# Seven-product (Strassen–Winograd) down projection for three of the four feed-forward blocks, with the layer-norm tile split into helpers

A Trainium2 kernel in Tile, reviewed for correctness before it was run.

## The reference

~~~python
import math
import jax, jax.numpy as jnp
from jax import lax
import numpy as np
D_MODEL = 1024
BATCH = 1
SEQ = 512
DEPTH = 2
CHUNK = 64
N_EVEN = (DEPTH + 1) // 2
N_ODD = DEPTH // 2
D_FF = 2816
DEEPNORM_ALPHA = (2 * DEPTH) ** 0.25
DEEPNORM_BETA = (8 * DEPTH) ** -0.25
LN_EPS = 1e-5
NEG_INF = -1e30
ATT_HEAD_DIM = 64
ATT_WIDTH = 3 * D_MODEL // 4
ATT_HEADS = ATT_WIDTH // ATT_HEAD_DIM
N_PREV_CHUNKS = 8
N_BAND = N_PREV_CHUNKS + 1
REL_CLIP = 128
SSM_WIDTH = D_MODEL - ATT_WIDTH
SSM_GROUP = 16
SSM_GROUPS = SSM_WIDTH // SSM_GROUP
SSM_STATE = 64
DT_MIN = 1e-3
DT_MAX = 1e-1
POOL_WINDOWS = (2, 4, 8, 16)
POOL_WIDTH = D_MODEL // 2
POOL_GROUP = POOL_WIDTH // len(POOL_WINDOWS)
SGU_WIDTH = D_MODEL - POOL_WIDTH
SGU_CHUNK = 128
SGU_HEADS = 4
SGU_HEAD_DIM = SGU_WIDTH // SGU_HEADS
AB_IN = 3 * ATT_WIDTH + SSM_WIDTH
CD_IN = POOL_WIDTH + 2 * SGU_WIDTH
kernel_name = 'hybrid_chunk_causal_encoder'
def layer_norm(x, g, b):
    xf = x.astype(jnp.float32)
    mu = jnp.mean(xf, axis=-1, keepdims=True)
    var = jnp.mean(jnp.square(xf - mu), axis=-1, keepdims=True)
    y = (xf - mu) * lax.rsqrt(var + LN_EPS)
    return (y * g.astype(jnp.float32) + b.astype(jnp.float32)).astype(x.dtype)
def swiglu(x, w_gate, w_up, w_down):
    return (jax.nn.silu(x @ w_gate) * (x @ w_up)) @ w_down
def chunk_attention(q, k, v, rel_bias):
    bsz, seq, heads, dh = q.shape
    nc = seq // CHUNK
    q = q.reshape(bsz, nc, CHUNK, heads, dh)
    pad = ((0, 0), (N_PREV_CHUNKS, 0), (0, 0), (0, 0), (0, 0))
    kp = jnp.pad(k.reshape(bsz, nc, CHUNK, heads, dh), pad)
    vp = jnp.pad(v.reshape(bsz, nc, CHUNK, heads, dh), pad)
    scores = jnp.concatenate(
        [jnp.einsum('bnqhd,bnkhd->bnhqk', q, kp[:, j:j + nc],
                    preferred_element_type=jnp.float32) for j in range(N_BAND)],
        axis=-1)
    qi = np.arange(CHUNK)[:, None]
    km = np.arange(N_BAND * CHUNK)[None, :]
    rel = np.clip(N_PREV_CHUNKS * CHUNK + qi - km, -REL_CLIP, REL_CLIP) + REL_CLIP
    bias = rel_bias[:, rel].astype(jnp.float32)
    chunk_ok = (np.arange(nc)[:, None] - N_PREV_CHUNKS + np.arange(N_BAND)[None, :]) >= 0
    valid = jnp.asarray(np.repeat(chunk_ok, CHUNK, axis=1))
    scores = scores * (dh ** -0.5) + bias[None, None]
    scores = jnp.where(valid[None, :, None, None, :], scores, NEG_INF)
    p = jax.nn.softmax(scores, axis=-1).astype(v.dtype)
    out = jnp.einsum('bnhqk,bnkhd->bnqhd', p[..., :CHUNK], vp[:, 0:nc])
    for j in range(1, N_BAND):
        out = out + jnp.einsum('bnhqk,bnkhd->bnqhd',
                               p[..., j * CHUNK:(j + 1) * CHUNK], vp[:, j:j + nc])
    return out.reshape(bsz, seq, heads * dh)
def _complex_linear_combine(e1, e2):
    a1r, a1i, b1r, b1i = e1
    a2r, a2i, b2r, b2i = e2
    ar = a2r * a1r - a2i * a1i
    ai = a2r * a1i + a2i * a1r
    br = a2r * b1r - a2i * b1i + b2r
    bi = a2r * b1i + a2i * b1r + b2i
    return (ar, ai, br, bi)
def s5_mixer(u, a_re, a_im, log_dt, b_re, b_im, c_re, c_im, d, w_glu, b_glu):
    bsz, seq, width = u.shape
    uf = u.astype(jnp.float32)
    ug = uf.reshape(bsz, seq, SSM_GROUPS, SSM_GROUP)
    a_re = a_re.astype(jnp.float32)
    a_im = a_im.astype(jnp.float32)
    dt = jnp.exp(log_dt.astype(jnp.float32))[:, None]
    mag = jnp.exp(dt * a_re)
    ang = dt * a_im
    ab_re = mag * jnp.cos(ang)
    ab_im = mag * jnp.sin(ang)
    den = a_re * a_re + a_im * a_im
    nr = ab_re - 1.0
    ni = ab_im
    coef_re = (nr * a_re + ni * a_im) / den
    coef_im = (ni * a_re - nr * a_im) / den
    b_re = b_re.astype(jnp.float32)
    b_im = b_im.astype(jnp.float32)
    bb_re = coef_re[..., None] * b_re - coef_im[..., None] * b_im
    bb_im = coef_re[..., None] * b_im + coef_im[..., None] * b_re
    bu_re = jnp.einsum('blgh,gph->lbgp', ug, bb_re)
    bu_im = jnp.einsum('blgh,gph->lbgp', ug, bb_im)
    shape_a = (seq, 1, SSM_GROUPS, SSM_STATE)
    at_re = jnp.broadcast_to(ab_re[None, None], shape_a)
    at_im = jnp.broadcast_to(ab_im[None, None], shape_a)
    _, _, s_re, s_im = lax.associative_scan(
        _complex_linear_combine, (at_re, at_im, bu_re, bu_im), axis=0)
    y = (jnp.einsum('lbgp,ghp->blgh', s_re, c_re.astype(jnp.float32))
         - jnp.einsum('lbgp,ghp->blgh', s_im, c_im.astype(jnp.float32)))
    y = y.reshape(bsz, seq, width) + d.astype(jnp.float32) * uf
    g = jax.nn.gelu(y)
    out = g * jax.nn.sigmoid(g @ w_glu.astype(jnp.float32) + b_glu.astype(jnp.float32))
    return out.astype(u.dtype)
def pool_mixer(xc, pool_w, pool_scale):
    bsz, seq, width = xc.shape
    xf = xc.astype(jnp.float32)
    cs = jnp.concatenate([jnp.zeros((bsz, 1, width), jnp.float32),
                          jnp.cumsum(xf, axis=1)], axis=1)
    t = np.arange(seq)
    outs = []
    for g, w in enumerate(POOL_WINDOWS):
        sl = slice(g * POOL_GROUP, (g + 1) * POOL_GROUP)
        lo = np.maximum(t + 1 - w, 0)
        cnt = np.minimum(t + 1, w).astype(np.float32)
        mean = (cs[:, 1:, sl] - cs[:, lo, sl]) / jnp.asarray(cnt)[None, :, None]
        outs.append(mean - xf[..., sl])
    pooled = jnp.stack(outs, axis=2)
    y = jnp.einsum('blgc,gcd->blgd', pooled, pool_w.astype(jnp.float32))
    y = y.reshape(bsz, seq, width) * pool_scale.astype(jnp.float32)
    return y.astype(xc.dtype)
def sgu_mixer(z, ln_g, ln_b, w_s, b_s):
    u, v = jnp.split(z, 2, axis=-1)
    v = layer_norm(v, ln_g, ln_b)
    bsz, seq, width = v.shape
    n = seq // SGU_CHUNK
    v = v.reshape(bsz, n, SGU_CHUNK, SGU_HEADS, SGU_HEAD_DIM)
    mask = jnp.tril(jnp.ones((SGU_CHUNK, SGU_CHUNK), dtype=w_s.dtype))
    sv = jnp.einsum('hts,bnshc->bnthc', w_s * mask[None], v) + b_s.T[None, None, :, :, None]
    return u * sv.reshape(bsz, seq, width)
def setup_inputs(seed: int = 0) -> dict:
    key = jax.random.key(seed)
    ks = iter(jax.random.split(key, 40))
    def nrm(shape, scale):
        return jax.random.normal(next(ks), shape, jnp.float32) * scale
    ne, no = N_EVEN, N_ODD
    x = nrm((BATCH, SEQ, D_MODEL), 1.0)
    ln_g = 1.0 + nrm((DEPTH, 3, D_MODEL), 0.02)
    ln_b = nrm((DEPTH, 3, D_MODEL), 0.02)
    ffn_w_gate = nrm((DEPTH, 2, D_MODEL, D_FF), D_MODEL ** -0.5)
    ffn_w_up = nrm((DEPTH, 2, D_MODEL, D_FF), D_MODEL ** -0.5)
    ffn_w_down = nrm((DEPTH, 2, D_FF, D_MODEL), D_FF ** -0.5 * DEEPNORM_BETA)
    ab_w_in = nrm((ne, D_MODEL, AB_IN), D_MODEL ** -0.5)
    ab_w_out = nrm((ne, D_MODEL, D_MODEL), D_MODEL ** -0.5 * DEEPNORM_BETA)
    att_rel_bias = nrm((ne, ATT_HEADS, 2 * REL_CLIP + 1), 0.5)
    ssm_shape = (ne, SSM_GROUPS, SSM_STATE)
    ssm_a_re = -0.5 + nrm(ssm_shape, 0.01)
    ssm_a_im = math.pi * jnp.arange(SSM_STATE, dtype=jnp.float32)[None, None, :] + nrm(ssm_shape, 0.01)
    ssm_log_dt = jax.random.uniform(next(ks), (ne, SSM_GROUPS), jnp.float32,
                                    minval=math.log(DT_MIN), maxval=math.log(DT_MAX))
    ssm_b_re = nrm((ne, SSM_GROUPS, SSM_STATE, SSM_GROUP), SSM_GROUP ** -0.5)
    ssm_b_im = nrm((ne, SSM_GROUPS, SSM_STATE, SSM_GROUP), SSM_GROUP ** -0.5)
    ssm_c_re = nrm((ne, SSM_GROUPS, SSM_GROUP, SSM_STATE), SSM_STATE ** -0.5)
    ssm_c_im = nrm((ne, SSM_GROUPS, SSM_GROUP, SSM_STATE), SSM_STATE ** -0.5)
    ssm_d = nrm((ne, SSM_WIDTH), 1.0)
    ssm_w_glu = nrm((ne, SSM_WIDTH, SSM_WIDTH), SSM_WIDTH ** -0.5)
    ssm_b_glu = nrm((ne, SSM_WIDTH), 0.01)
    cd_w_in = nrm((no, D_MODEL, CD_IN), D_MODEL ** -0.5)
    cd_w_out = nrm((no, D_MODEL, D_MODEL), D_MODEL ** -0.5 * DEEPNORM_BETA)
    pool_w = nrm((no, len(POOL_WINDOWS), POOL_GROUP, POOL_GROUP), POOL_GROUP ** -0.5)
    pool_scale = 1.0 + nrm((no, POOL_WIDTH), 0.02)
    sgu_ln_g = 1.0 + nrm((no, SGU_WIDTH), 0.02)
    sgu_ln_b = nrm((no, SGU_WIDTH), 0.02)
    sgu_w_s = nrm((no, SGU_HEADS, SGU_CHUNK, SGU_CHUNK), 0.5 * SGU_CHUNK ** -0.5)
    sgu_b_s = 1.0 + nrm((no, SGU_HEADS, SGU_CHUNK), 0.01)
    return {'x': x, 'ln_g': ln_g, 'ln_b': ln_b,
            'ffn_w_gate': ffn_w_gate, 'ffn_w_up': ffn_w_up, 'ffn_w_down': ffn_w_down,
            'ab_w_in': ab_w_in, 'ab_w_out': ab_w_out, 'att_rel_bias': att_rel_bias,
            'ssm_a_re': ssm_a_re, 'ssm_a_im': ssm_a_im, 'ssm_log_dt': ssm_log_dt,
            'ssm_b_re': ssm_b_re, 'ssm_b_im': ssm_b_im, 'ssm_c_re': ssm_c_re,
            'ssm_c_im': ssm_c_im, 'ssm_d': ssm_d, 'ssm_w_glu': ssm_w_glu,
            'ssm_b_glu': ssm_b_glu, 'cd_w_in': cd_w_in, 'cd_w_out': cd_w_out,
            'pool_w': pool_w, 'pool_scale': pool_scale, 'sgu_ln_g': sgu_ln_g,
            'sgu_ln_b': sgu_ln_b, 'sgu_w_s': sgu_w_s, 'sgu_b_s': sgu_b_s}
def reference(x, ln_g, ln_b, ffn_w_gate, ffn_w_up, ffn_w_down, ab_w_in, ab_w_out,
              att_rel_bias, ssm_a_re, ssm_a_im, ssm_log_dt, ssm_b_re, ssm_b_im,
              ssm_c_re, ssm_c_im, ssm_d, ssm_w_glu, ssm_b_glu, cd_w_in, cd_w_out,
              pool_w, pool_scale, sgu_ln_g, sgu_ln_b, sgu_w_s, sgu_b_s):
    bsz, seq, _ = x.shape
    for l in range(DEPTH):
        x = layer_norm(DEEPNORM_ALPHA * x + 0.5 * swiglu(x, ffn_w_gate[l, 0], ffn_w_up[l, 0],
                                                         ffn_w_down[l, 0]),
                       ln_g[l, 0], ln_b[l, 0])
        i = l // 2
        if l % 2 == 0:
            h = x @ ab_w_in[i]
            hs = (bsz, seq, ATT_HEADS, ATT_HEAD_DIM)
            q = h[..., :ATT_WIDTH].reshape(hs)
            k = h[..., ATT_WIDTH:2 * ATT_WIDTH].reshape(hs)
            v = h[..., 2 * ATT_WIDTH:3 * ATT_WIDTH].reshape(hs)
            us = h[..., 3 * ATT_WIDTH:]
            ya = chunk_attention(q, k, v, att_rel_bias[i])
            yb = s5_mixer(us, ssm_a_re[i], ssm_a_im[i], ssm_log_dt[i], ssm_b_re[i],
                          ssm_b_im[i], ssm_c_re[i], ssm_c_im[i], ssm_d[i],
                          ssm_w_glu[i], ssm_b_glu[i])
            mix = jnp.concatenate([ya, yb], axis=-1) @ ab_w_out[i]
        else:
            h = x @ cd_w_in[i]
            yc = pool_mixer(h[..., :POOL_WIDTH], pool_w[i], pool_scale[i])
            yd = sgu_mixer(jax.nn.gelu(h[..., POOL_WIDTH:]), sgu_ln_g[i], sgu_ln_b[i],
                           sgu_w_s[i], sgu_b_s[i])
            mix = jnp.concatenate([yc, yd], axis=-1) @ cd_w_out[i]
        x = layer_norm(DEEPNORM_ALPHA * x + mix, ln_g[l, 1], ln_b[l, 1])
        x = layer_norm(DEEPNORM_ALPHA * x + 0.5 * swiglu(x, ffn_w_gate[l, 1], ffn_w_up[l, 1],
                                                         ffn_w_down[l, 1]),
                       ln_g[l, 2], ln_b[l, 2])
    return x
_first_inputs = setup_inputs
def setup_inputs(seed=0):
    import zlib
    import numpy as np
    out = dict(_first_inputs(seed))
    spreads = {}
    factors = {'att_rel_bias': 3.382,
     'ssm_a_re': 64.0,
     'ssm_a_im': 56.536,
     'ssm_log_dt': 55.592,
     'ssm_b_re': 64.0,
     'ssm_b_im': 64.0,
     'ssm_c_re': 64.0,
     'ssm_c_im': 64.0,
     'ssm_b_glu': 64.0,
     'pool_scale': 30.967,
     'sgu_ln_g': 64.0,
     'sgu_ln_b': 64.0,
     'sgu_b_s': 64.0}
    for name, (base, spread) in spreads.items():
        noise = np.random.default_rng([zlib.crc32(name.encode()), seed]).standard_normal(out[name].shape)
        drawn = base * np.exp(spread * noise) if base else spread * noise
        out[name] = __import__('jax').numpy.asarray(drawn.astype(out[name].dtype))
    for name, factor in factors.items():
        out[name] = (out[name] * factor).astype(out[name].dtype)
    return out
_narrow_inputs = setup_inputs
def setup_inputs(seed=0):
    out = dict(_narrow_inputs(seed))
    wider = {'ssm_b_glu': 3.35,
     'pool_scale': 5.93,
     'sgu_ln_g': 11.45,
     'sgu_ln_b': 11.64,
     'sgu_b_s': 8.83}
    for name, times in wider.items():
        mean = out[name].mean()
        out[name] = (mean + times * (out[name] - mean)).astype(out[name].dtype)
    return out
_drawn_inputs = setup_inputs
def setup_inputs(seed=0):
    import zlib
    import numpy as np
    out = dict(_drawn_inputs(seed))
    spreads = {}
    factors = {'ssm_w_glu': 3.489}
    for name, (base, spread) in spreads.items():
        noise = np.random.default_rng([zlib.crc32(name.encode()), seed]).standard_normal(out[name].shape)
        drawn = base * np.exp(spread * noise) if base else spread * noise
        out[name] = __import__('jax').numpy.asarray(drawn.astype(out[name].dtype))
    for name, factor in factors.items():
        out[name] = (out[name] * factor).astype(out[name].dtype)
    return out
~~~

## The kernel before

This version passed the check below.

Parts that the change does not touch are left out, as marked.

~~~python
import math
from contextlib import contextmanager
import concourse.bass as bass
import concourse.tile as tile
from concourse import mybir
from concourse.masks import make_identity
from concourse._compat import with_exitstack
F32 = mybir.dt.float32
F32R = mybir.dt.float32r
I32 = mybir.dt.int32
AF = mybir.ActivationFunctionType
ALU = mybir.AluOpType
P = 128
SEQ = 512
D = 1024
NT = SEQ // P
NK = D // P
DFF = 2816
NF = DFF // P
HEADS = 12
NPAIR = HEADS // 2
AW = 768
G = 16
GH = 16
SCH = 8
NC = SEQ // SCH
ALPHA = float(4 ** 0.25)
EPS = 1e-5
RAW = 4
LATE = 3
NEG = -1e30
GELU_C = math.sqrt(2.0 / math.pi)
QSLOTS = 9
S5STEPS = (0, 4, 2, 1, 1, 1, 1)
NSLOTS = 14
MAGIC = 12582912.0
# ... lines 37 to 42 left out
class Trunk:
    def __init__(self, ctx, tc):
        self.tc = tc
        self.nc = tc.nc
        self.const = ctx.enter_context(tc.tile_pool(name="const", bufs=1))
        self.ident = self.const.tile([P, P], F32, name="ident")
        make_identity(self.nc, self.ident)
        self.cst = self.const.tile([P, 2], F32, name="cst")
        self.nc.gpsimd.memset(self.cst[:, 0:1], -0.5)
        self.nc.gpsimd.memset(self.cst[:, 1:2], -1.0 / D)
        self.xp = ctx.enter_context(tc.tile_pool(name="xp", bufs=1))
        self.xh = self.xp.tile([P, NK, SEQ], F32R, name="xh")
        self.xl = self.xp.tile([P, NK, SEQ], F32R, name="xl")
        self.w = ctx.enter_context(tc.tile_pool(name="w", bufs=5))
        self.sm = ctx.enter_context(tc.tile_pool(name="sm", bufs=4))
        self.ps = ctx.enter_context(tc.tile_pool(name="psum", bufs=8, space=bass.MemoryType.PSUM))
        self.pending = []
        self.got, self.coming = [], []
        self.dram = ctx.enter_context(tc.tile_pool(name="dram", bufs=1, space=bass.MemoryType.DRAM))
    @contextmanager
    def as_written(self, *engines):
        ins = self.nc.cur_bb.bb.instructions
        last = ins[-1]
        yield
        start = next(k for k in reversed(range(len(ins))) if ins[k] is last) + 1
        info = mybir.DependencyInfo(mybir.DependencyClass.NoSync, mybir.DependencyReason.DATA)
        for e in engines:
            todo = [i for i in ins[start:] if i.engine == e]
            for a, b in zip(todo, todo[1:]):
                self.tc.add_manual_dep(b, a.name, info, reason="as_written")
    def bank(self):
        return self.ps.tile([P, 512], F32, tag="ps", name="ps")
    def split(self, src, hi, lo, scale=1.0):
        nc = self.nc
        nc.scalar.activation(out=hi, in_=src, func=AF.Copy, scale=scale)
        if isinstance(scale, float) and scale == 1.0:
            nc.vector.tensor_tensor(out=lo, in0=src, in1=hi.bitcast(F32), op=ALU.subtract)
        else:
            nc.vector.scalar_tensor_tensor(out=lo, in0=src, scalar=scale, in1=hi.bitcast(F32),
                                           op0=ALU.mult, op1=ALU.subtract)
    def load(self, ap, shape):
        if self.got:
            return self.got.pop(0)
        return self.halves(self.fetch(ap, shape), shape)
    def fetch(self, ap, shape):
        raw = self.w.tile([P] + shape, F32, tag="raw", name="raw", bufs=RAW)
        self.nc.sync.dma_start(raw, ap)
        return raw
    def halves(self, raw, shape):
        hi = self.w.tile([P] + shape, F32R, tag="whi", name="whi")
        lo = self.w.tile([P] + shape, F32R, tag="wlo", name="wlo")
        self.split(raw, hi, lo)
        return hi, lo
    def load_next(self):
        if self.coming:
            self.got, got = [], self.got
            got.append(self.load(*self.coming.pop(0)))
            self.got = got
    def mm3(self, ps, ah, al, bh, bl, start, stop):
        mm = self.nc.tensor.matmul
        mm(ps, ah, bh, start=start, stop=False)
        mm(ps, ah, bl, start=False, stop=False)
        mm(ps, al, bh, start=False, stop=stop)
    def to_xt(self, t, src):
        for h in range(2):
            p = self.bank()
            for j in range(4):
                k = 4 * h + j
                self.nc.tensor.transpose(p[:, j * P:(j + 1) * P], src[:, k * P:(k + 1) * P], self.ident)
            pv = p.rearrange("p (j c) -> p j c", j=4)
            self.split(pv, self.xh[:, 4 * h:4 * h + 4, t * P:(t + 1) * P],
                       self.xl[:, 4 * h:4 * h + 4, t * P:(t + 1) * P])
    def rstd(self, var, scale, eps):
        nc = self.nc
        v = self.sm.tile([P, 2], F32, name="rs")
        nc.gpsimd.tensor_scalar(out=v[:, 0:1], in0=var, scalar1=scale, scalar2=eps, op0=ALU.mult, op1=ALU.add)
        nc.gpsimd.tensor_tensor(out=v[:, 1:2], in0=v[:, 0:1], in1=self.cst[:, 0:1], op=ALU.pow)
        return v[:, 1:2]
    def ln_params(self, g_ap, b_ap):
        g = self.w.tile([P, D], F32, tag="raw", name="lng", bufs=RAW)
        b = self.w.tile([P, D], F32, tag="raw", name="lnb", bufs=RAW)
        self.nc.sync.dma_start(g, g_ap.partition_broadcast(P))
        self.nc.sync.dma_start(b, b_ap.partition_broadcast(P))
        return g, b
    def ln_tile(self, t, z, p0, p1, yscale, g, b, out=None, spill=None):
        nc = self.nc
        s = self.sm.tile([P, 6], F32, name="st")
        for h, p in enumerate((p0, p1)):
            zz = z[:, h * 512:(h + 1) * 512]
            nc.vector.scalar_tensor_tensor(out=zz, in0=p, scalar=yscale, in1=zz, op0=ALU.mult, op1=ALU.add,
                                           accum_out=s[:, h:h + 1])
        nmu = s[:, 2:3]
        nc.vector.scalar_tensor_tensor(out=nmu, in0=s[:, 0:1], scalar=s[:, 1:2], in1=self.cst[:, 1:2],
                                       op0=ALU.add, op1=ALU.mult)
        for h, p in enumerate((p0, p1)):
            nc.scalar.activation(out=p, in_=z[:, h * 512:(h + 1) * 512], func=AF.Square, bias=nmu,
                                 accum_out=s[:, 3 + h:4 + h])
        n = self.w.tile([P, D], F32, tag="zf", name="zf", bufs=2)
        nc.vector.scalar_tensor_tensor(out=n, in0=z, scalar=nmu, in1=g, op0=ALU.add, op1=ALU.mult)
        nc.gpsimd.tensor_tensor(out=s[:, 5:6], in0=s[:, 3:4], in1=s[:, 4:5], op=ALU.add)
        rs = self.rstd(s[:, 5:6], 1.0 / D, EPS)
        if out is not None:
            for h in range(2):
                c = slice(h * 512, h * 512 + 512)
                nc.vector.scalar_tensor_tensor(out=n[:, c], in0=n[:, c], scalar=rs, in1=b[:, c], op0=ALU.mult, op1=ALU.add)
                nc.sync.dma_start(out[:, c], n[:, c])
            return
        nc.vector.scalar_tensor_tensor(out=n, in0=n, scalar=rs, in1=b, op0=ALU.mult, op1=ALU.add)
        def finish():
            self.to_xt(t, n)
            if spill is not None:
                nc.scalar.activation(out=n, in_=n, func=AF.Copy, scale=ALPHA)
                nc.sync.dma_start(spill[t], n)
            else:
                nc.scalar.activation(out=z, in_=n, func=AF.Copy, scale=ALPHA)
        self.pending.append(finish)
    def flush(self, keep=0):
        while len(self.pending) > keep:
            self.pending.pop(0)()
    def cols(self, bks, stat, a=0, b=SEQ):
        for k in range(NK):
            for bk, f in bks:
                hi, lo = stat(k, f)
                self.mm3(bk[:, a:b], hi, lo, self.xh[:, k, a:b], self.xl[:, k, a:b], k == 0, k == NK - 1)
    def load_x(self, x, xt):
        raw = []
        for t in range(NT):
            self.nc.sync.dma_start(xt[t], x[t * P:(t + 1) * P])
            if t < 2:
                raw.append(self.fetch(*self.coming[t]))
        with self.as_written(mybir.EngineType.Activation, mybir.EngineType.DVE):
            for t in range(2):
                self.to_xt(t, xt[t])
                self.got.append(self.halves(raw[t], self.coming[t][1]))
        for t in range(2, NT):
            self.pending.append(lambda t=t: self.to_xt(t, xt[t]))
    def ffn(self, xt, wg, wu, wd, g_ap, b_ap, out=None, spill=None, fetch=None, side=None, res=4):
        nc, tc = self.nc, self.tc
        with tc.tile_pool(name="act", bufs=1, reuse_waits="tile") as ap, \
                tc.tile_pool(name="at", bufs=2, reuse_waits="tile") as at:
            late = LATE if side is not None else 0
            early = NF - 2 * late
            act = [ap.tile([P, 2, SEQ], F32R, name=f"act{f}") for f in range(early)]
            steps = iter(())
            with self.as_written(*([mybir.EngineType.PE] if late else [])):
                for fg in range(NF // 2):
                    if fg == 1 and late:
                        steps = side([ap.tile([P, 2048], F32R if i == LATE - 1 else F32, tag=f"late{i}", name=f"side{i}")
                                      for i in range(LATE)])
                    if fg and late:
                        for _ in zip(range(S5STEPS[fg - 1] if 2 * fg < early else 99), steps):
                            pass
                    if 2 * fg >= early:
                        a = ap.tile([P, 2, 2, SEQ], F32R, tag=f"late{fg - early // 2}", name="actl")
                        act += [a[:, 0], a[:, 1]]
                    bk, jobs = {}, []
                    for m, W in enumerate((wg, wu)):
                        Wv = W.rearrange("(k p) f -> p k f", p=P)
                        for f in range(2):
                            bk[m, f] = self.bank()
                        wt = [self.load(Wv[:, kh * 4:kh * 4 + 4, fg * 256:fg * 256 + 256], [4, 256]) for kh in range(2)]
                        jobs.append(([(bk[m, f], f) for f in range(2)],
                                     lambda k, f, wt=wt: [w[:, k % 4, f * P:f * P + P] for w in wt[k // 4]]))
                        if not self.pending:
                            self.cols(*jobs.pop())
                    if jobs:
                        for m in range(2):
                            self.cols(*jobs[m], 0, 256)
                            self.flush(0 if late else 1 - m)
                        for m in range(2):
                            self.cols(*jobs[m], 256, SEQ)
                    for f in range(2):
                        th = at.tile([P, SEQ], F32, name="th")
                        nc.scalar.activation(out=th, in_=bk[0, f], func=AF.Tanh, scale=0.5)
                        nc.vector.scalar_tensor_tensor(out=th, in0=th, scalar=1.0, in1=bk[0, f],
                                                       op0=ALU.add, op1=ALU.mult)
                        nc.vector.tensor_tensor(out=th, in0=th, in1=bk[1, f], op=ALU.mult)
                        self.split(th, act[fg * 2 + f][:, 0], act[fg * 2 + f][:, 1])
            if fetch is not None:
                xt = fetch()
            bk = [[self.bank() for _ in range(2)] for _ in range(NT)]
            def down(F, t, hi, lo, hs=(0, 1)):
                for h in hs:
                    self.mm3(bk[t][h], act[F][:, 0, t * P:t * P + P], act[F][:, 1, t * P:t * P + P],
                             hi[:, h * 512:h * 512 + 512], lo[:, h * 512:h * 512 + 512],
                             F == 0, F == NF - 1)
            for F in range(NF - res):
                hi, lo = self.load(wd[F * P:F * P + P], [D])
                for t in range(NT):
                    down(F, t, hi, lo)
            kept = [self.load(wd[F * P:F * P + P], [D]) for F in range(NF - res, NF)]
            g, b = self.ln_params(g_ap, b_ap)
            for t in range(NT):
                for h in range(2):
                    for r in range(res):
                        down(NF - res + r, t, *kept[r], hs=(h,))
                    self.flush(1)
                if t >= NT - 2:
                    self.load_next()
                self.ln_tile(t, xt[t], bk[t][0], bk[t][1], 0.25, g, b,
                             None if out is None else out[t * P:(t + 1) * P], spill)
    def out_proj(self, W, stat, order, get_z, g_ap, b_ap, spill=None):
        Wv = W.rearrange("(c p) d -> p c d", p=P)
        groups = [order[i:i + 2] for i in range(0, 8, 2)]
        res = {}
        ba = []
        def part(bk, t, c, h, hi, lo, i):
            sh, sl = stat[c]
            self.mm3(bk, sh[:, t * P:t * P + P], sl[:, t * P:t * P + P], hi, lo, i == 0, i == 7)
        def fetch(grp, h):
            raw = Wv[:, grp[0]:grp[1] + 1, h * 512:h * 512 + 512]
            return self.load(raw, [2, 512])
        nxt = fetch(groups[0], 0)
        yield
        for gi, grp in enumerate(groups):
            hi, lo = nxt
            if gi == 0:
                ba += [self.bank() for _ in range(NT)]
            for i, c in enumerate(grp):
                for t in range(NT):
                    part(ba[t], t, c, 0, hi[:, i], lo[:, i], gi * 2 + i)
                    if i == 1 and t == 0 and gi < 3:
                        nxt = fetch(groups[gi + 1], 0)
                    yield
        kept = [fetch(grp, 1) for grp in groups]
        g, b = self.ln_params(g_ap, b_ap)
        for t in range(NT):
            bb = self.bank()
            for gi, grp in enumerate(groups):
                hi, lo = kept[gi]
                for i, c in enumerate(grp):
                    part(bb, t, c, 1, hi[:, i], lo[:, i], gi * 2 + i)
                if gi == 1:
                    self.flush(1)
            if t >= NT - 2:
                self.load_next()
            self.ln_tile(t, get_z(t), ba[t], bb, 1.0, g, b, None, spill)
    def gelu2(self, y, out, tmp):
        nc = self.nc
        nc.scalar.activation(out=tmp, in_=y, func=AF.Square)
        nc.vector.tensor_scalar(out=tmp, in0=tmp, scalar1=0.044715, scalar2=1.0, op0=ALU.mult, op1=ALU.add)
        nc.vector.tensor_tensor(out=tmp, in0=tmp, in1=y, op=ALU.mult)
        nc.scalar.activation(out=tmp, in_=tmp, func=AF.Tanh, scale=GELU_C)
        nc.vector.scalar_tensor_tensor(out=out, in0=tmp, scalar=1.0, in1=y, op0=ALU.add, op1=ALU.mult)
    def vexp(self, x, xc, kf, p):
        nc = self.nc
        ts, stt = nc.vector.tensor_scalar, nc.vector.scalar_tensor_tensor
        ts(out=xc, in0=x, scalar1=-87.3, scalar2=88.0, op0=ALU.max, op1=ALU.min)
        ts(out=kf, in0=xc, scalar1=LOG2E, scalar2=MAGIC, op0=ALU.mult, op1=ALU.add)
        ts(out=kf, in0=kf, scalar1=MAGIC, scalar2=None, op0=ALU.subtract)
        stt(out=xc, in0=kf, scalar=-LN2_HI, in1=xc, op0=ALU.mult, op1=ALU.add)
        stt(out=xc, in0=kf, scalar=-LN2_LO, in1=xc, op0=ALU.mult, op1=ALU.add)
# ... lines 295 to 298 left out
        ts(out=kf.bitcast(I32), in0=kf, scalar1=127.0, scalar2=8388608.0, op0=ALU.add, op1=ALU.mult)
        nc.vector.tensor_tensor(out=p, in0=p, in1=kf, op=ALU.mult)
        return p
    def s5_prepare(self, pk_ap, slots):
        nc = self.nc
        c = self.const
        self.mag8 = c.tile([P, G], F32, name="mag8")
        self.bg = c.tile([P, 2], F32, name="bglu")
        self.s5d = {n: self.dram.tile([P, G * P], F32, name="s5" + n) for n in ("bh", "bl", "ch", "cl", "th", "tl")}
        self.s5r = [self.dram.tile([P, G * NC], F32, name=f"s5r{i}") for i in range(2)]
        self.us_d = self.dram.tile([SEQ, G * GH], F32, name="us_d")
        tt, ts, stt = nc.vector.tensor_tensor, nc.vector.tensor_scalar, nc.vector.scalar_tensor_tensor
        free = [[t, 0] for t in slots[:-1]]
        def take(*shape):
            n = math.prod(shape)
            for f in free:
                if f[1] + n <= 2048:
                    v = f[0][:, f[1]:f[1] + n]
                    f[1] += n
                    names = "abc"[:len(shape)]
                    return v if len(shape) == 1 else v.rearrange(
                        f"p ({' '.join(names)}) -> p {' '.join(names)}", **dict(zip(names, shape)))
            raise ValueError("no room")
        pk = take(3 * G + 4 * G * GH + G + 2)
        nc.sync.dma_start(pk, pk_ap)
        are, aim, ldt = (pk[:, i * G:(i + 1) * G] for i in range(3))
        bst, bsw, cst, csw = (pk[:, 3 * G + i * 256:3 * G + (i + 1) * 256].rearrange("p (g h) -> p g h", h=GH)
                              for i in range(4))
        dcol = pk[:, 3 * G + 1024:4 * G + 1024]
        ts(out=self.bg, in0=pk[:, 4 * G + 1024:], scalar1=0.5, scalar2=None, op0=ALU.mult)
        sgn = take(1)
        nc.gpsimd.memset(sgn[0:64], 1.0)
        nc.gpsimd.memset(sgn[64:128], -1.0)
        t1, t2 = take(G), take(G)
        def unit(cn, sn):
            tt(out=t1, in0=cn, in1=cn, op=ALU.mult)
            tt(out=t2, in0=sn, in1=sn, op=ALU.mult)
            tt(out=t1, in0=t1, in1=t2, op=ALU.add)
            ts(out=t1, in0=t1, scalar1=-0.5, scalar2=1.5, op0=ALU.mult, op1=ALU.add)
            tt(out=cn, in0=cn, in1=t1, op=ALU.mult)
            tt(out=sn, in0=sn, in1=t1, op=ALU.mult)
        dt = self.vexp(ldt, take(G), take(G), take(G))
        yield
        m = take(G)
        tt(out=m, in0=dt, in1=are, op=ALU.mult)
        mg = self.vexp(m, take(G), take(G), take(G))
        yield
        r, kf = take(G), take(G)
        tt(out=r, in0=dt, in1=aim, op=ALU.mult)
        ts(out=kf, in0=r, scalar1=1.0 / (2 * math.pi), scalar2=MAGIC, op0=ALU.mult, op1=ALU.add)
        ts(out=kf, in0=kf, scalar1=MAGIC, scalar2=None, op0=ALU.subtract)
        for cst_ in (TP1, TP2, TP3):
            stt(out=r, in0=kf, scalar=-cst_, in1=r, op0=ALU.mult, op1=ALU.add)
        ts(out=r, in0=r, scalar1=0.5, scalar2=None, op0=ALU.mult)
        x2, sh, ch, sn, cn = take(G), take(G), take(G), take(G), take(G)
        tt(out=x2, in0=r, in1=r, op=ALU.mult)
        def horner(out, coefs):
# ... lines 356 to 368 left out
        PR = take(G, SCH + 1)
        PI = take(G, SCH + 1)
# ... lines 371 to 390 left out
        RR = take(G, SCH)
        RI = take(G, SCH)
# ... lines 393 to 413 left out
        V = take(G, GH)
        W = take(G, GH)
        X = take(G, GH)
# ... lines 417 to 490 left out
    def mix_ab(self, W, Wout, rel, wglu, g_ap, b_ap, xspill, spill):
# ... lines 492 to 494 left out
        with tc.tile_pool(name="m1", bufs=1, reuse_waits="tile") as m1, \
                tc.tile_pool(name="m2", bufs=2, reuse_waits="tile") as m2:
            strips = []
            for i in range(2):
                s = m1.tile([P, 512], F32, name=f"strip{i}")
# ... lines 500 to 511 left out
            def values(r, tiles):
                if 2 * r not in vt:
                    for p in (2 * r, 2 * r + 1):
                        vt[p] = m1.tile([P, NT, 4, 64], F32R, tag="vy", name=f"v{p}", bufs=6)
# ... lines 516 to 528 left out
            def qk(p, out):
                for nm, sc in (("q", -0.125), ("k", 1.0)):
# ... lines 531 to 536 left out
                    h = m2.tile([P, SEQ], F32R, tag=nm + "h", name=nm + "h")
                    l = m2.tile([P, SEQ], F32R, tag=nm + "l", name=nm + "l")
# ... lines 539 to 542 left out
            def strip(n):
                s = strips[n % 2]
                rp = m2.tile([P, 256], F32, tag="rp", name="rp", bufs=1)
# ... lines 546 to 550 left out
            def scores(p, q_h, q_l, k_h, k_l, pr):
                pr += [m2.tile([P, 1280], F32, tag="pr", name="pr") for _ in range(2)]
                sums = [self.sm.tile([P, 4], F32, name="sums") for _ in range(2)]
                mx = [self.sm.tile([P, 4], F32, name="mx") for _ in range(2)]
# ... lines 555 to 588 left out
            def weigh(n, pr):
                p, h = n // 2, n % 2
                if h == 0:
                    yf[0] = m1.tile([P, SEQ], F32, tag="yf", name="yf")
                tmp = m1.tile([P, SEQ], F32, tag="ytmp", name="ytmp")
# ... lines 594 to 600 left out
                for parts in (((0, 0, 512),), ((1, 0, 384),), ((2, 0, 256), (3, 256, 128))):
                    if len(wait) == 2:
                        product(*wait.pop(0))
                    bk = self.bank()
                    n = 0
# ... lines 606 to 609 left out
                    ph = m2.tile([P, SEQ], F32R, tag="ph", name="ph")
                    pl = m2.tile([P, SEQ], F32R, tag="pl", name="pl")
                    self.split(bk[:, :n], ph[:, :n], pl[:, :n])
                    wait.append((parts, ph, pl))
                    yield
                product(*wait[0])
# ... lines 616 to 620 left out
                if h == 1:
                    y = m1.tile([P, 2, SEQ], F32R, tag="vy", name=f"y{p}", bufs=6)
# ... lines 623 to 625 left out
            def s5_in(tiles):
                hl = weights["us"]
                for t in tiles:
# ... lines 629 to 633 left out
                    ut = m1.tile([P, 256], F32, tag="tg", name="ut", bufs=2)
                    nc.scalar.activation(out=ut, in_=bk[:, 0:256], func=AF.Copy)
                    nc.sync.dma_start(self.us_d[t * P:(t + 1) * P], ut)
            def s5_u(uh, ul):
                zt = self.w.tile([P, SCH, P], F32, tag="zf", name="zt", bufs=2)
                z = m1.tile([P, 8, SCH, GH], F32, tag="sz", name="sz")
# ... lines 640 to 654 left out
            def s5_s():
                sh = m1.tile([P, G, NC], F32R, tag="ssh", name="ssh")
                sl = m1.tile([P, G, NC], F32R, tag="ssl", name="ssl")
# ... lines 658 to 660 left out
            def mats(name, gc, tags=None):
                out = []
                for i, x in enumerate("hl"):
                    if tags:
                        t = m1.tile([P, 4, P], F32R, tag=tags[i], name="st" + x)
                    else:
                        t = m2.tile([P, 4, P], F32R, tag="st" + x, name="st" + x)
# ... lines 668 to 671 left out
            def s5_state(j, uh, ul, sh, sl):
                gs = slice(8 * j, 8 * j + 8)
                rc = m1.tile([P, 512], F32, tag="rc", name="rc")
                rs = m1.tile([P, 512], F32, tag="rs", name="rs")
# ... lines 676 to 687 left out
                a, b, c = (m1.tile([P, 512], F32, tag="t" + x, name="t" + x) for x in "abc")
# ... lines 689 to 713 left out
            def s5_out(q, uh, ul, sh, sl, z):
                y = m1.tile([P, 512], F32, tag="tg", name="y5", bufs=2)
                t = m1.tile([P, 512], F32, tag="tc", name="t5")
# ... lines 717 to 731 left out
                yield
            def s5_turn(z, gth, banks):
                for q in range(2):
                    bk = self.bank()
# ... lines 736 to 742 left out
            def s5_glu(gh, gl, banks):
                hi, lo = weights["glu"]
                yh = m1.tile([P, 2, SEQ], F32R, tag="ssh", name="ybh")
                yl = m1.tile([P, 2, SEQ], F32R, tag="ssl", name="ybl")
                for j in range(2):
# ... lines 748 to 753 left out
                    th = m1.tile([P, 512], F32, tag="tg", name="th5", bufs=2)
# ... lines 755 to 777 left out
            u = [m1.tile([P, G, NC], F32R, tag=t, name=t) for t in ("uh", "ul")]
# ... lines 779 to 788 left out
            def get_z(t):
                z = m2.tile([P, D], F32, tag="pr", name="z")
# ... lines 791 to 794 left out
            def others(p):
# ... lines 796 to 803 left out
                if p == 2:
                    ys.append(m1.tile([P, SCH, P], F32, tag="sz", name="sz"))
# ... lines 806 to 810 left out
                if p == 4:
                    gth.extend(m1.tile([P, 2, SEQ], F32R, tag=t, name="g" + t) for t in ("uh", "ul"))
# ... lines 813 to 865 left out
    def mix_cd(self, W, Wout, pool_w, pool_s, ln2, wsT, b_s, xt, g_ap, b_ap):
# ... lines 867 to 869 left out
        PAD = 16
        with tc.tile_pool(name="n1", bufs=1, reuse_waits="tile") as n1, \
                tc.tile_pool(name="n2", bufs=2, reuse_waits="tile") as n2:
            lgb = n1.tile([P, 2, 512], F32, name="lgb")
            nc.sync.dma_start(lgb, ln2.partition_broadcast(P))
            bsb = n1.tile([P, 4, P], F32, name="bsb")
            nc.sync.dma_start(bsb, b_s.partition_broadcast(P))
            psc = n1.tile([P, 4], F32, name="psc")
            nc.sync.dma_start(psc, pool_s)
            wsr = n1.tile([P, 4, P], F32, name="wsr")
# ... lines 880 to 882 left out
            wsh = n1.tile([P, 4, P], F32R, name="wsh")
            wsl = n1.tile([P, 4, P], F32R, name="wsl")
            self.split(wsr, wsh, wsl)
            pwr = n1.tile([P, 4, P], F32, name="pwr")
            nc.sync.dma_start(pwr, pool_w.rearrange("g c d -> c g d"))
            pwh = n1.tile([P, 4, P], F32R, name="pwh")
            pwl = n1.tile([P, 4, P], F32R, name="pwl")
            self.split(pwr, pwh, pwl)
            inv = n1.tile([P, PAD], F32, name="inv")
            for i in range(PAD):
                nc.gpsimd.memset(inv[:, i:i + 1], 1.0 / (i + 1))
            pad = [n1.tile([P, PAD + SEQ], F32, name=f"pad{i}") for i in range(3)]
# ... lines 895 to 905 left out
            vh = [n1.tile([P, 512], F32R, name=f"vh{t}") for t in range(NT)]
            vl = [n1.tile([P, 512], F32R, name=f"vl{t}") for t in range(NT)]
            for t in range(NT):
                v = n2.tile([P, 512], F32, tag="v", name="v")
                tmp = n2.tile([P, 512], F32, tag="vt", name="vt")
                self.gelu2(bks[t], v, tmp)
                st = self.sm.tile([P, 6], F32, name="st1")
                mv = self.sm.tile([P, 2], F32, name="mv")
                nc.vector.bn_stats(out=st, in_=v)
                nc.vector.bn_aggr(out=mv, in_=st)
                rs = self.rstd(mv[:, 1:2], 1.0, 4 * EPS)
                stt(out=v, in0=v, scalar=mv[:, 0:1], in1=lgb[:, 0], op0=ALU.subtract, op1=ALU.mult)
                stt(out=v, in0=v, scalar=rs, in1=lgb[:, 1], op0=ALU.mult, op1=ALU.add)
                self.split(v, vh[t], vl[t])
            stat = []
            def cols(c0):
                hi, lo = self.load(Wv[:, :, c0:c0 + P], [NK, P])
                bk = self.bank()
                for k in range(NK):
                    self.mm3(bk, hi[:, k], lo[:, k], self.xh[:, k], self.xl[:, k], k == 0, k == NK - 1)
                return bk
            pooled, ug = {}, {}
            def pool_in(g, bk):
                w = 2 << g
                a = pad[0]
                nc.scalar.activation(out=a[:, PAD:], in_=bk, func=AF.Copy)
                cur = a
                for i in range(g + 1):
# ... lines 934 to 937 left out
                m = n2.tile([P, SEQ], F32, tag="pm", name="pm")
                stt(out=m[:, w - 1:], in0=cur[:, PAD + w - 1:], scalar=1.0 / w, in1=a[:, PAD + w - 1:],
                    op0=ALU.mult, op1=ALU.subtract)
                tt(out=m[:, 0:w - 1], in0=cur[:, PAD:PAD + w - 1], in1=inv[:, 0:w - 1], op=ALU.mult)
                tt(out=m[:, 0:w - 1], in0=m[:, 0:w - 1], in1=a[:, PAD:PAD + w - 1], op=ALU.subtract)
                mh = n2.tile([P, SEQ], F32R, tag="mh", name="mh")
                ml = n2.tile([P, SEQ], F32R, tag="ml", name="ml")
                self.split(m, mh, ml)
                pooled[g] = (mh, ml)
            def result(i, src, scale):
                yh = n1.tile([P, SEQ], F32R, name=f"yh{i}")
                yl = n1.tile([P, SEQ], F32R, name=f"yl{i}")
                self.split(src, yh, yl, scale)
                stat.append((yh, yl))
            def pool_out(g):
                bk = self.bank()
                self.mm3(bk, pwh[:, g], pwl[:, g], *pooled[g], True, True)
                result(g, bk, psc[:, g:g + 1])
            def gate_in(h, bk):
                u = n2.tile([P, SEQ], F32, tag="v", name="u")
                tmp = n2.tile([P, SEQ], F32, tag="vt", name="vt")
                self.gelu2(bk, u, tmp)
                ug[h] = u
            def gate_out(h):
                sv = self.bank()
                for n in range(NT):
                    self.mm3(sv[:, n * P:(n + 1) * P], vh[n][:, h * P:(h + 1) * P], vl[n][:, h * P:(h + 1) * P],
                             wsh[:, h], wsl[:, h], True, True)
                svv = sv.rearrange("p (n t) -> p n t", n=NT)
                s = n2.tile([P, NT, P], F32, tag="pm", name="s")
                tt(out=s, in0=svv, in1=bsb[:, h].unsqueeze(1).to_broadcast([P, NT, P]), op=ALU.add)
                sf = s.rearrange("p n t -> p (n t)")
                tt(out=sf, in0=sf, in1=ug[h], op=ALU.mult)
                result(4 + h, sf, 0.5)
            pool_in(0, cols(0))
            pool_in(1, cols(P))
            pool_in(2, cols(2 * P))
            pool_out(0)
            pool_in(3, cols(3 * P))
            pool_out(1)
            gate_in(0, cols(4 * P))
            pool_out(2)
            gate_in(1, cols(5 * P))
            pool_out(3)
            gate_out(0)
            gate_in(2, cols(6 * P))
            gate_out(1)
            gate_in(3, cols(7 * P))
            gate_out(2)
            gate_out(3)
            for _ in self.out_proj(Wout, stat, list(range(8)), lambda t: xt[t], g_ap, b_ap):
                pass
@with_exitstack
def kernel_body(ctx, tc, x, ln_g, ln_b, wg, wu, wd, ab_in, ab_out, rel, s5pk, w_glu,
                      cd_in, cd_out, pool_w, pool_s, sgu_ln, wsT, b_s, out):
    k = Trunk(ctx, tc)
    s0 = [k.dram.tile([P, D], F32, name=f"s0_{t}") for t in range(NT)]
    s1 = [k.dram.tile([P, D], F32, name=f"s1_{t}") for t in range(NT)]
    def first(W, c0, n):
        Wv, w = W.rearrange("(k p) f -> p k f", p=P), 1024 // n
        k.coming = [(Wv[:, i * w:i * w + w, c0:c0 + n], [w, n]) for i in range(2)]
    with tc.tile_pool(name="xa", bufs=1, reuse_waits="tile") as xa:
        def x_tiles():
            pairs = [xa.tile([P, 2, D], F32, tag=f"x{i}", name=f"x{i}") for i in range(2)]
            return [pairs[t // 2][:, t % 2] for t in range(NT)]
        def x_again():
            xt = x_tiles()
            for t in range(NT):
                tc.nc.sync.dma_start(xt[t], x[t * P:(t + 1) * P])
                tc.nc.scalar.activation(out=xt[t], in_=xt[t], func=AF.Copy, scale=ALPHA)
            return xt
        def side(slots):
            return k.s5_prepare(s5pk, [xa.tile([P, 2048], F32, tag=f"x{i}", name=f"xs{i}") for i in range(2)] + slots)
        first(wg[0, 0], 0, 256)
        k.load_x(x, x_tiles())
        first(ab_in, 2 * AW, 256)
        k.ffn(None, wg[0, 0], wu[0, 0], wd[0, 0], ln_g[0, 0], ln_b[0, 0], spill=s0, side=side, fetch=x_again)
    first(wg[0, 1], 0, 256)
    k.mix_ab(ab_in, ab_out, rel, w_glu, ln_g[0, 1], ln_b[0, 1], s0, s1)
    with tc.tile_pool(name="xb", bufs=1, reuse_waits="tile") as xb:
        xt = [xb.tile([P, D], F32, name=f"xb{t}") for t in range(NT)]
        def x_back():
            for t in range(NT):
                tc.nc.sync.dma_start(xt[t], s1[t])
            return xt
        first(wg[1, 0], 0, 256)
        k.ffn(xt, wg[0, 1], wu[0, 1], wd[0, 1], ln_g[0, 2], ln_b[0, 2], fetch=x_back)
        first(cd_in, 1024, 512)
        k.ffn(xt, wg[1, 0], wu[1, 0], wd[1, 0], ln_g[1, 0], ln_b[1, 0])
        first(wg[1, 1], 0, 256)
        k.mix_cd(cd_in, cd_out, pool_w, pool_s, sgu_ln, wsT, b_s, xt, ln_g[1, 1], ln_b[1, 1])
        k.ffn(xt, wg[1, 1], wu[1, 1], wd[1, 1], ln_g[1, 2], ln_b[1, 2], out=out)
def _layout(i):
    import numpy as np
    idx = np.clip(128 + np.arange(P)[:, None] - np.arange(256)[None, :], -128, 128) + 128
    are, aim = (np.tile(i[n][0].T, (2, 1)) for n in ("ssm_a_re", "ssm_a_im"))
    ldt = np.tile(i["ssm_log_dt"][0][None, :], (P, 1))
    br, bi = (i[n][0].transpose(1, 0, 2).reshape(64, -1) for n in ("ssm_b_re", "ssm_b_im"))
    cr, ci = (i[n][0].transpose(2, 0, 1).reshape(64, -1) for n in ("ssm_c_re", "ssm_c_im"))
    dcol = np.tile(i["ssm_d"][0].reshape(G, GH).T, (SCH, 1))
    s5pk = np.concatenate(
        [are, aim, ldt, np.concatenate([br, bi]), np.concatenate([bi, br]), np.concatenate([cr, ci]),
         np.concatenate([ci, cr]), dcol, i["ssm_b_glu"][0].reshape(2, P).T], axis=1)
    return {
        "x": i["x"][0], "ln_g": i["ln_g"], "ln_b": i["ln_b"],
        "wg": i["ffn_w_gate"], "wu": i["ffn_w_up"], "wd": i["ffn_w_down"],
        "ab_in": i["ab_w_in"][0], "ab_out": i["ab_w_out"][0],
        "rel": i["att_rel_bias"][0][:, idx].transpose(1, 0, 2),
# ... lines 1046 to 1051 left out
def kernel(**inputs):
    import numpy as _np
    import concourse.bacc as _bacc
    import concourse.tile as _tile
    from concourse import mybir as _mybir
    from concourse.bass_utils import run_bass_kernel_spmd as _run
    nc = _bacc.Bacc("TRN2", target_bir_lowering=False, num_devices=1)
    arrays, args = {}, []
    for name, a in _layout({n: _np.asarray(v) for n, v in inputs.items()}).items():
        a = _np.ascontiguousarray(a)
        arrays[f"in_{name}_dram"] = a
        args.append(nc.dram_tensor(f"in_{name}_dram", a.shape, _mybir.dt.from_np(a.dtype), kind="ExternalInput").ap())
    args.append(nc.dram_tensor("out_0_dram", (SEQ, D), _mybir.dt.float32, kind="ExternalOutput").ap())
    with _tile.TileContext(nc) as tc:
        kernel_body(tc, *args)
    r = _run(nc, [arrays], core_ids=[0])
    return r.results[0]["out_0_dram"].reshape(1, SEQ, D)
~~~

## The change

The down projection of the last three feed-forward blocks is rewritten so that, for 16 of the 22 hidden slices, each 2×2 block product takes seven block multiplications instead of eight. Sums of activation blocks are formed once when the gate output leaves PSUM, and sums of weight blocks are formed on VectorE after loading. Shared products stay in their PSUM banks, are read out partway, and are then accumulated onto further. The remaining six hidden slices keep the plain form and feed the same layer-norm tail, so TensorE issues fewer matmuls.

~~~diff
--- before.py
+++ after.py
@@ -1,6 +1,7 @@
 import math
 from contextlib import contextmanager
+from functools import partial
 import concourse.bass as bass
 import concourse.tile as tile
 from concourse import mybir
 from concourse.masks import make_identity
@@ -97,10 +98,10 @@
         if self.coming:
             self.got, got = [], self.got
             got.append(self.load(*self.coming.pop(0)))
             self.got = got
-    def mm3(self, ps, ah, al, bh, bl, start, stop):
-        mm = self.nc.tensor.matmul
+    def mm3(self, ps, ah, al, bh, bl, start, stop, onto=False):
+        mm = partial(self.nc.tensor.matmul, skip_group_check=onto)
         mm(ps, ah, bh, start=start, stop=False)
         mm(ps, ah, bl, start=False, stop=False)
         mm(ps, al, bh, start=False, stop=stop)
     def to_xt(self, t, src):
@@ -124,18 +125,21 @@
         self.nc.sync.dma_start(g, g_ap.partition_broadcast(P))
         self.nc.sync.dma_start(b, b_ap.partition_broadcast(P))
         return g, b
     def ln_tile(self, t, z, p0, p1, yscale, g, b, out=None, spill=None):
-        nc = self.nc
         s = self.sm.tile([P, 6], F32, name="st")
         for h, p in enumerate((p0, p1)):
-            zz = z[:, h * 512:(h + 1) * 512]
-            nc.vector.scalar_tensor_tensor(out=zz, in0=p, scalar=yscale, in1=zz, op0=ALU.mult, op1=ALU.add,
-                                           accum_out=s[:, h:h + 1])
+            self.add_to(z[:, h * 512:(h + 1) * 512], p, yscale, s[:, h:h + 1])
+        self.ln_rest(t, z, s, (p0, p1), g, b, out, spill)
+    def add_to(self, zz, p, scale, total=None):
+        self.nc.vector.scalar_tensor_tensor(out=zz, in0=p, scalar=scale, in1=zz, op0=ALU.mult, op1=ALU.add,
+                                            **({} if total is None else {"accum_out": total}))
+    def ln_rest(self, t, z, s, junk, g, b, out=None, spill=None):
+        nc = self.nc
         nmu = s[:, 2:3]
         nc.vector.scalar_tensor_tensor(out=nmu, in0=s[:, 0:1], scalar=s[:, 1:2], in1=self.cst[:, 1:2],
                                        op0=ALU.add, op1=ALU.mult)
-        for h, p in enumerate((p0, p1)):
+        for h, p in enumerate(junk):
             nc.scalar.activation(out=p, in_=z[:, h * 512:(h + 1) * 512], func=AF.Square, bias=nmu,
                                  accum_out=s[:, 3 + h:4 + h])
         n = self.w.tile([P, D], F32, tag="zf", name="zf", bufs=2)
         nc.vector.scalar_tensor_tensor(out=n, in0=z, scalar=nmu, in1=g, op0=ALU.add, op1=ALU.mult)
@@ -240,8 +244,142 @@
                 if t >= NT - 2:
                     self.load_next()
                 self.ln_tile(t, xt[t], bk[t][0], bk[t][1], 0.25, g, b,
                              None if out is None else out[t * P:(t + 1) * P], spill)
+    def ffn7(self, xt, wg, wu, wd, g_ap, b_ap, out=None, fetch=None, groups=(4, 4), res=4):
+        nc, tc = self.nc, self.tc
+        tt = nc.vector.tensor_tensor
+        wv = wd.rearrange("(j two p) d -> two p j d", two=2, p=P)
+        b11, b12, b21, b22 = (wv[i][:, :, c:c + 512] for i in range(2) for c in (0, 512))
+        first = [sum(groups[:i]) for i in range(len(groups) + 1)]
+        n7 = first[-1]
+        with tc.tile_pool(name="act", bufs=1, reuse_waits="tile") as ap, \
+                tc.tile_pool(name="at", bufs=2, reuse_waits="tile") as at:
+            slots = {}
+            def slot():
+                return ap.tile([P, 2, 7, 256], F32R, tag="sl", name="sl", bufs=max(groups))
+            def up(fg):
+                bk, jobs = {}, []
+                for m, W in enumerate((wg, wu)):
+                    Wv = W.rearrange("(k p) f -> p k f", p=P)
+                    for f in range(2):
+                        bk[m, f] = self.bank()
+                    wt = [self.load(Wv[:, kh * 4:kh * 4 + 4, fg * 256:fg * 256 + 256], [4, 256]) for kh in range(2)]
+                    jobs.append(([(bk[m, f], f) for f in range(2)],
+                                 lambda k, f, wt=wt: [w[:, k % 4, f * P:f * P + P] for w in wt[k // 4]]))
+                    if not self.pending:
+                        self.cols(*jobs.pop())
+                if jobs:
+                    for m in range(2):
+                        self.cols(*jobs[m], 0, 256)
+                        self.flush(1 - m)
+                    for m in range(2):
+                        self.cols(*jobs[m], 256, SEQ)
+                plain = fg >= n7
+                if plain:
+                    flat = slot().rearrange("p a b c -> p (a b c)")
+                else:
+                    hb = at.tile([P, 8, 256], F32, name="hb")
+                for f in range(2):
+                    th = at.tile([P, SEQ], F32, name="th")
+                    nc.scalar.activation(out=th, in_=bk[0, f], func=AF.Tanh, scale=0.5)
+                    nc.vector.scalar_tensor_tensor(out=th, in0=th, scalar=1.0, in1=bk[0, f],
+                                                   op0=ALU.add, op1=ALU.mult)
+                    if plain:
+                        tt(out=th, in0=th, in1=bk[1, f], op=ALU.mult)
+                        slots[2 * fg + f] = [flat[:, f * 1024 + i * 512:f * 1024 + i * 512 + 512] for i in range(2)]
+                        self.split(th, *slots[2 * fg + f])
+                    else:
+                        tt(out=hb[:, 0::7] if f == 0 else hb[:, 1:3], in0=th.rearrange("p (a c) -> p a c", a=2),
+                           in1=bk[1, f].rearrange("p (a c) -> p a c", a=2), op=ALU.mult)
+                if plain:
+                    return
+                tt(out=hb[:, 3], in0=hb[:, 7], in1=hb[:, 2], op=ALU.subtract)
+                tt(out=hb[:, 5], in0=hb[:, 0], in1=hb[:, 7], op=ALU.subtract)
+                tt(out=hb[:, 4], in0=hb[:, 3], in1=hb[:, 0], op=ALU.subtract)
+                tt(out=hb[:, 6], in0=hb[:, 1], in1=hb[:, 4], op=ALU.add)
+                slots[fg] = sl = slot()
+                self.split(hb[:, 0:7], sl[:, 0], sl[:, 1])
+            def part(b, banks, js, w, start, stop, onto=False):
+                hi, lo = w
+                for i, j in enumerate(js):
+                    for t in range(2):
+                        c = slice(t * P, t * P + P)
+                        self.mm3(banks[t], slots[j][:, 0, b, c], slots[j][:, 1, b, c], hi[:, i], lo[:, i],
+                                 start and i == 0, stop and i == len(js) - 1, onto)
+            def down(gi):
+                js = list(range(first[gi], first[gi + 1]))
+                units = [js[i:i + 2] for i in range(0, len(js), 2)]
+                Y, Z, X, V = ([self.bank() for _ in range(2)] for _ in range(4))
+                def take(banks, half, col, scale):
+                    for t in range(2):
+                        self.add_to(xt[2 * half + t][:, col * 512:col * 512 + 512], banks[t], scale)
+                held = []
+                for u in units:
+                    shape, rows = [len(u), 512], slice(u[0], u[-1] + 1)
+                    at_end = u is units[0], u is units[-1]
+                    w11, w12 = (ap.tile([P] + shape, F32, tag=n, name=n, bufs=2) for n in ("b11", "b12"))
+                    w21 = self.fetch(b21[:, rows], shape)
+                    p2 = self.halves(w21, shape)
+                    nc.sync.dma_start(w11, b11[:, rows])
+                    p1 = self.halves(w11, shape)
+                    nc.sync.dma_start(w12, b12[:, rows])
+                    w22 = self.fetch(b22[:, rows], shape)
+                    t1 = self.w.tile([P] + shape, F32, tag="raw", name="raw", bufs=RAW)
+                    tt(out=t1, in0=w11, in1=w12, op=ALU.add)
+                    tt(out=w12, in0=w12, in1=w22, op=ALU.add)
+                    tt(out=w11, in0=w11, in1=w12, op=ALU.add)
+                    tt(out=w21, in0=w21, in1=w11, op=ALU.add)
+                    q4 = self.halves(w21, shape)
+                    q5 = self.halves(t1, shape)
+                    part(1, Y, u, p2, *at_end)
+                    part(2, Z, u, q4, *at_end)
+                    part(0, X, u, p1, *at_end)
+                    part(3, V, u, q5, *at_end)
+                    held.append((u, shape, rows, w11, w12))
+                take(Y, 0, 0, 0.25)
+                take(Z, 1, 0, 0.25)
+                take(X, 0, 0, 0.25)
+                take(V, 1, 1, 0.25)
+                for u, shape, rows, w11, w12 in held:
+                    part(4, X, u, self.halves(w11, shape), False, u is units[-1], True)
+                take(X, 0, 1, -0.25)
+                for u, shape, rows, w11, w12 in held:
+                    part(6, V, u, self.load(b22[:, rows], shape), False, u is units[-1], True)
+                take(V, 0, 1, 0.25)
+                for u, shape, rows, w11, w12 in held:
+                    part(5, X, u, self.halves(w12, shape), False, u is units[-1], True)
+                take(X, 1, 1, -0.25)
+                take(X, 1, 0, 0.25)
+            with self.as_written(mybir.EngineType.PE):
+                for fg in range(NF // 2):
+                    up(fg)
+                    if fg == 0 and fetch is not None:
+                        xt = fetch()
+                    if fg + 1 in first:
+                        down(first.index(fg + 1) - 1)
+            bk = [[self.bank() for _ in range(2)] for _ in range(NT)]
+            def rest(F, t, hi, lo, hs=(0, 1)):
+                for h in hs:
+                    self.mm3(bk[t][h], slots[F][0][:, t * P:t * P + P], slots[F][1][:, t * P:t * P + P],
+                             hi[:, h * 512:h * 512 + 512], lo[:, h * 512:h * 512 + 512],
+                             F == 2 * n7, F == NF - 1)
+            slots = {F: s for F, s in slots.items() if F >= 2 * n7}
+            for F in range(2 * n7, NF - res):
+                hi, lo = self.load(wd[F * P:F * P + P], [D])
+                for t in range(NT):
+                    rest(F, t, hi, lo)
+            kept = [self.load(wd[F * P:F * P + P], [D]) for F in range(NF - res, NF)]
+            g, b = self.ln_params(g_ap, b_ap)
+            for t in range(NT):
+                for h in range(2):
+                    for r in range(res):
+                        rest(NF - res + r, t, *kept[r], hs=(h,))
+                    self.flush(1)
+                if t >= NT - 2:
+                    self.load_next()
+                self.ln_tile(t, xt[t], bk[t][0], bk[t][1], 0.25, g, b,
+                             None if out is None else out[t * P:(t + 1) * P])
     def out_proj(self, W, stat, order, get_z, g_ap, b_ap, spill=None):
         Wv = W.rearrange("(c p) d -> p c d", p=P)
         groups = [order[i:i + 2] for i in range(0, 8, 2)]
         res = {}
@@ -1020,14 +1158,14 @@
             for t in range(NT):
                 tc.nc.sync.dma_start(xt[t], s1[t])
             return xt
         first(wg[1, 0], 0, 256)
-        k.ffn(xt, wg[0, 1], wu[0, 1], wd[0, 1], ln_g[0, 2], ln_b[0, 2], fetch=x_back)
+        k.ffn7(xt, wg[0, 1], wu[0, 1], wd[0, 1], ln_g[0, 2], ln_b[0, 2], fetch=x_back)
         first(cd_in, 1024, 512)
-        k.ffn(xt, wg[1, 0], wu[1, 0], wd[1, 0], ln_g[1, 0], ln_b[1, 0])
+        k.ffn7(xt, wg[1, 0], wu[1, 0], wd[1, 0], ln_g[1, 0], ln_b[1, 0])
         first(wg[1, 1], 0, 256)
         k.mix_cd(cd_in, cd_out, pool_w, pool_s, sgu_ln, wsT, b_s, xt, ln_g[1, 1], ln_b[1, 1])
-        k.ffn(xt, wg[1, 1], wu[1, 1], wd[1, 1], ln_g[1, 2], ln_b[1, 2], out=out)
+        k.ffn7(xt, wg[1, 1], wu[1, 1], wd[1, 1], ln_g[1, 2], ln_b[1, 2], out=out)
 def _layout(i):
     import numpy as np
     idx = np.clip(128 + np.arange(P)[:, None] - np.arange(256)[None, :], -128, 128) + 128
     are, aim = (np.tile(i[n][0].T, (2, 1)) for n in ("ssm_a_re", "ssm_a_im"))
~~~

## The check

The check is the build for the chip, then a run in the instruction-level simulator with its race detector on. The run must end, and the outputs must be finite and agree with the reference within bounds. The ways it can end:

A. it passes
B. a data race: two accesses to the same memory (SBUF, PSUM or DRAM) that nothing orders, a PSUM bank conflict among them
C. a semaphore race: a wait that different increments can meet, or an increment or clear that is not ordered with a wait and can change what the wait sees
D. deadlock or hang: instructions wait on each other for ever, whether the build finds the cycle, the simulator stops, or the run times out
E. NaN or inf turns up in an output or on the way
F. wrong values: finite, but they differ from the reference by more than the check allows
G. a read of memory that was never written or still holds another tile's data, or an access out of bounds
H. the build refuses the kernel: no space, an operand or instruction that the hardware rules do not allow, or a check of the builder such as low-precision accumulation
I. the chip stops the program with an error

## The review, before the run

**Algebra (wrong values).** `hb[:, 0::7]` puts A11 in slot 0 and A21 in slot 7. `hb[:, 1:3]` holds A12 and A22. The sums give hb3=A21−A22, hb5=A11−A21, hb4=A21−A22−A11 and hb6=A12+A21−A22−A11.

Weights: t1=B11+B12 is formed before `w12` is overwritten with B12+B22. Then w11=B11+B12+B22, and w21 is the sum of all four blocks. `p1` and `p2` are split before those in-place adds.

- C11 = Y+X = A12·B21 + A11·B11. Correct.
- C12 = V−X, after parts 4 and 6, reduces to A11·B12 + A12·B22. Correct.
- After part 5, X = (A21−A22)·B11 − A22·(B12+B22).
- C22 = (A21−A22)(B11+B12) − X = A21·B12 + A22·B22. Correct.
- C21 = A22·ΣB + X = A21·B11 + A22·B21. Correct.

The signs and quadrants in all the `take` calls match. The 0.25 scale matches the old `yscale`.

**Weight view.** `"(j two p) d -> two p j d"` gives rows 256j+128i+p. That pairs slices 2j and 2j+1 exactly as `up(fg)` produces them.

**PSUM groups, the place deserving least trust.** Y, Z, X and V take two banks each, which is all 8. `at_end` starts a bank only in the first unit at i=0 and closes it in the last unit. Parts 4, 5 and 6 reopen X or V with start False and `skip_group_check=True`. The Trainium skill's PSUM page says `last_mm` has no effect and that reads and VectorE writes leave the written bits alone. Every matmul covers all 128 partitions × 512 columns, so the bits are set everywhere and the later matmuls add. No other `start` hits those banks meanwhile. Each `take` precedes the next `part` in program order, so Tile orders the read before the new write.

**SBUF space.**
- New: `sl` 4×14336, `b11` and `b12` 4×4096, `hb` 2×8192, `th` 2×2048, total 94208 bytes per partition.
- Old: 22×4096 + 2×2048, also 94208. It fits.

**Slots and deadlock.**
- Group 0 uses four `sl` slots, fg 4 waits for the end of `down(0)`, and the three plain groups use three.
- `b11` and `b12` have two slots for two units.
- `raw` (4 slots): per unit w21, w22 and t1. w21 is freed by the q4 split, w22 by the w12 add and t1 by the q5 split. None of these needs a later unit.
- `whi` (5 slots): four per unit, and `part(1, Y, …)` frees p2 first. Nothing waits on a tile written later in code.
- - The `as_written` chain on PE follows program order and nothing waits on a tile written later in code, so it closes no cycle. `up(4)` can reuse the Y and Z banks after their takes.
- The tail keeps 4 `whi` slots and 2 `raw` slots, as in `ffn`.

**Residual stream.** `take` updates `xt` early, so pending finishes must come first. Two are pending at entry. `up(0)` then calls `self.flush(1 - m)` for m=0 and 1, which empties the list before `xt = fetch()` and before any `down`. The `s1` spill DMA therefore precedes `x_back` in program order. `take` sees the rebound `xt` through the closure.

**Uninitialised reads.** All eight `hb` rows are written, and the split reads 0:7. The plain view reads only the 2048 elements it writes.

**Keys and ranges.** `first=[0,4,8]`. Winograd keys are 0–7 and plain keys are 16–21. `rest` starts at F==16 and stops at F==21. `self.got` is emptied by the first two loads of `up(0)`, so later `load` calls really fetch.

**LN refactor.** `accum_out` still sums the final z, and `ln_rest` keeps the same body.

**Dtypes.** Every `mm3` operand in `ffn7` is F32R written by `split`. VectorE operations take at most one PSUM input.

**Numerics.** Block sums enlarge intermediates by a small factor. The hi/lo three-pass product keeps near-fp32 error, and layer norms follow. The cost should be a few times a very small error.

Remaining doubt: builder acceptance of the skipped group check and the stepped slice, and an unusually tight bound.

A 0.86, B 0.02, C 0.005, D 0.03, E 0.005, F 0.035, G 0.01, H 0.03, I 0.005.

Forecast: A

## The result

The version passed the check. It also gave the right result on a Trainium2 chip.

## Why

**Banks that are read and then added to again.** X and V are filled, taken, and extended with `start` False, for example `part(4, X, u, self.halves(w11, shape), False, u is units[-1], True)`. On the chip such a matmul adds where the written bit is set. By the Trainium skill's PSUM page, `last_mm` has no observable effect and VectorE accesses leave the bits alone. Each X or V bank was first written over all 128 partitions and 512 columns, so every bit is set. Nothing else starts a group in those banks before their last take. Passing start True on part 4 would have discarded A11·B11 and spoiled C12, C21 and C22.

**The order of takes.** The scheme needs X at three stages and V at two.
- `take(X, 0, 0, 0.25)` must see only A11·B11, so it stands before part 4.
- `take(V, 1, 1, 0.25)` must see only (A21−A22)(B11+B12), so it stands before part 6.
- `take(X, 0, 1, -0.25)` comes after part 4 and before part 5.

Tile orders a read before a later write to the same bank, so source order is what counts. Moving a take past the next `part` that adds to its banks would raise no error and give finite wrong values.

**In-place weight sums.** `p2` and `p1` split the raw B21 and B11 before `w21` and `w11` are overwritten. `t1` reads `w12` before `tt(out=w12, in0=w12, in1=w22, op=ALU.add)`. Swapping those two adds would put B22 into `t1`. `w22` is not kept, so part 6 loads `b22` again.

**Block layout.** `"(j two p) d -> two p j d"` maps rows 256j+128i+p, which matches hidden slices 2j and 2j+1 made by `up(j)`. `hb[:, 0::7]` selects rows 0 and 7, which hold A11 and A21. With these, all four output blocks reduce to the plain product.

**Slots.** `slot()` has `bufs=max(groups)`, which is 4. `up(0)` to `up(3)` fill four, `down(0)` reads them, and only then does `up(4)` ask again. With three slots the split in `up(3)` would stand earlier in code and wait for slot 0. The last reader of slot 0, part 5 in `down(0)`, stands later, and the TensorE chain puts it behind parts that read `slots[3]`. That would be a cycle.

The eight banks of `down` fill the pool exactly. The banks that `up` used are released by earlier code. The new SBUF tiles come to 94208 bytes per partition, the same as the old act and `th` tiles.

**Residual.** `take` adds into `xt` long before the tail, so the leftover `finish` calls must already have run. Two are pending at entry, and `self.flush(1 - m)` over m=0 and m=1 runs both inside `up(0)`. In the first call this puts the `spill` writes to `s1` before `x_back` reads them. In the later calls it puts `out=z` before the first `take`. In those later calls a finish left pending past `down(0)` would have overwritten the partial sums.

**Not settled.** The result gives no error size, so the margin to the bound is unknown. No timing is shown. Whether the check would refuse the reopened groups without `skip_group_check=onto` is not run.

## On a chip

A simulator pass leaves open whether the chip's written bits really survive the reads in the middle of X and V, since a mistake there gives wrong numbers and no error. The PSUM page says that only TensorE instructions change them and that the hardware allows a synchronised read in the middle of a group, and the right result on a Trainium2 chip agrees. Speed stays open: TensorE issues fewer matmuls, but no timing is shown.

## The review in hindsight

The review was right. The deciding step was to follow the contents of X and V through every `take` and `part` and reduce each output block: "C12 = V−X, after parts 4 and 6, reduces to A11·B12 + A12·B22". Together with the bit argument ("Every matmul covers all 128 partitions × 512 columns, so the bits are set everywhere") this closed the most dangerous place. The slot counts and the check that pending finishes are flushed before `fetch()` closed the next two.

One step rests on less than the others. "The cost should be a few times a very small error" is an estimate with no computed bound behind it. The pass shows it was good enough, not how good.

## What to carry to other kernels

When a kernel reads a PSUM bank and then goes on accumulating into it, write down the bank's contents at every read. Check that no `start` hits that bank in between, and that the first matmuls set the written bits of every element added to later. When sums are formed in place, check that each copy or split of the old value stands before the overwrite. When a residual is updated earlier than before, check that every deferred writer of it has been flushed by then.
